# A change to a kernel

A Trainium2 kernel in Tile. Each change is traced through the code before it is run; then its result is given, and at the end why.

## The inputs

From the reference program:

~~~python
D_MODEL = 1024
BATCH = 1
SEQ = 512
DEPTH = 1
GRID_W = 64
CTX_LEN = 256
HG_HEADS = 4
HG_HEAD_DIM = 128
HG_WIDTH = HG_HEADS * HG_HEAD_DIM
DN_HEADS = 4
DN_HEAD_DIM = 128
DN_WIDTH = DN_HEADS * DN_HEAD_DIM
MIX_WIDTH = HG_WIDTH + DN_WIDTH
HG_CHUNK = 32
DN_CHUNK = 64
CONV_SIZE = 3
N_GROUPS = 4
EXPERTS_PER_GROUP = 4
N_EXPERTS = N_GROUPS * EXPERTS_PER_GROUP
TOP_K_IN_GROUP = 2
EXPERT_FF = 512
NORM_EPS = 1e-6
IN_SPLITS = [HG_WIDTH] * 5 + [DN_WIDTH] * 4 + [DN_HEADS] * 4
IN_COLS = sum(IN_SPLITS)
DEPTH_2 = 2
HEAD_DIM = 64
ROPE_THETA = 10000.0
Q_BLOCK = 128
EPS = 1e-6
N_MOD = 6
DIFF_HEADS = 4
DIFF_QK_DIM = HEAD_DIM
DIFF_V_DIM = 2 * HEAD_DIM
GQA_Q_HEADS = 8
GQA_KV_HEADS = 2
GQA_GROUP = GQA_Q_HEADS // GQA_KV_HEADS
ATTN_IN = DIFF_HEADS * (4 * DIFF_QK_DIM + DIFF_V_DIM) + (GQA_Q_HEADS + 2 * GQA_KV_HEADS) * HEAD_DIM
ATTN_OUT = DIFF_HEADS * DIFF_V_DIM + GQA_Q_HEADS * HEAD_DIM
SGU_DIM = D_MODEL
SGU_GROUPS = 4
SGU_CHUNK = 128
FFN_DIM = 2816
CONV_W = 3
def setup_inputs(seed=0):
    out = dict(first_inputs(seed))
    for name, value in second_inputs(seed + 1).items():
        if name != "x":
            out[name + "_2"] = value
    return out
def setup_inputs(seed=0):
    import zlib
    import numpy as np
    out = dict(_drawn_inputs(seed))
    spreads = {}
    factors = {'ctx': 3.984,
     'c_ctx': 6.634,
     'norm1_w': 7.722,
     'norm2_w': 6.238,
     'hg_norm_w': 8.0,
     'dn_norm_w': 8.0,
     'b_group': 8.0,
     'b_expert': 29.238,
     'final_norm_w': 2.741,
     'diff_lq1_2': 22.328,
     'diff_lq2_2': 3.477,
     'diff_lk2_2': 2.988,
     'diff_subln_2': 13.068,
     'gqa_q_norm_2': 8.0,
     'gqa_k_norm_2': 8.0,
     'sgu_b_s_2': 7.483,
     'ffn_conv_b_2': 19.026,
     'ffn_norm_2': 3.804,
     'diff_lk1_2': 8.0,
     'sgu_v_norm_2': 6.918}
    for name, (base, spread) in spreads.items():
        noise = np.random.default_rng([zlib.crc32(name.encode()), seed]).standard_normal(out[name].shape)
        drawn = base * np.exp(spread * noise) if base else spread * noise
        out[name] = jnp.asarray(drawn.astype(out[name].dtype))
    for name, factor in factors.items():
        out[name] = (out[name] * factor).astype(out[name].dtype)
    return out
~~~

## The kernel

This version passes the check below. Parts that the changes do not touch are left out, as marked.

~~~python
import math
from contextlib import ExitStack, contextmanager
from itertools import chain
import numpy as np
import concourse.bass as bass
import concourse.tile as tile
from concourse.bass import ds
from concourse import mybir
F32 = mybir.dt.float32
F32R = mybir.dt.float32r
BF16 = mybir.dt.bfloat16
I32 = mybir.dt.int32
# ... lines 13 to 16 left out
AX = mybir.AxisListType
PSUM = bass.MemoryType.PSUM
P = 128
D = 1024
KD = 8
T = 512
# ... lines 23 to 25 left out
def const_arrays():
    cst = {}
    cst["ident"] = np.eye(P, dtype=np.float32)
# ... lines 29 to 41 left out
    for k, v in cst.items():
        v = v.reshape(P, -1)
        names[k] = (off, v.shape[1])
        cols.append(v)
        off += v.shape[1]
    return names, np.ascontiguousarray(np.concatenate(cols, axis=1), dtype=np.float32)
CST_NAMES, CST = const_arrays()
def rope_tables():
    inv = (np.float32(10000.0) ** (-np.arange(16, dtype=np.float32) / np.float32(16))).astype(np.float32)
    tok = np.arange(T)
    ang = np.concatenate([(tok // 64)[:, None].astype(np.float32) * inv,
                          (tok % 64)[:, None].astype(np.float32) * inv], axis=1).astype(np.float32)
    cos, sin = np.cos(ang), np.sin(ang)
    toks = lambda a: a.reshape(4, P, -1).transpose(1, 0, 2)
    return np.concatenate([toks(a).reshape(P, -1) for a in (np.repeat(cos, 2, axis=1), sin, -sin)], axis=1)
# ... lines 57 to 75 left out
SB = np.ascontiguousarray(SM.sum(axis=1)[:, :7].reshape(P, -1))
SM = np.ascontiguousarray(SM[:, :, 2:7].reshape(P, -1))
VEC_ROWS = [
    ("c", 8), ("c_ctx", 8), ("c_2", 8), ("c_ctx_2", 8), ("norm1_w", 8), ("norm2_w", 8),
    ("final_norm_w", 8), ("mix_norm_2", 16), ("ffn_norm_2", 16), ("final_norm_2", 8),
    ("b_mod", 48), ("ada_b_2", 96), ("dn_conv_w", 108), ("ffn_conv_b_2", 88), ("ffn_conv_w_2", 264), ("sgu_b_s_2", 4),
# ... lines 82 to 88 left out
def vec_layout(inputs):
    return np.concatenate([np.asarray(inputs[n]).reshape(-1, P) for n, _ in VEC_ROWS]).T
def feature_major(a):
    return np.asarray(a)[0].T.reshape(KD, P, -1).transpose(1, 0, 2)
def router_layout(inputs):
# ... lines 94 to 97 left out
    b = np.concatenate([np.asarray(inputs[n]).reshape(1, -1) for n in ("b_group", "b_expert")], axis=1)
    return w.reshape(P, -1), b
def in_turn(parts, most, every, fill=None, newest=False):
    parts, active, turn, more = iter(parts), [], 0, True
    while active or more:
        if more and len(active) < most and turn % every == 0 or not active:
            part = next(parts, None)
            more = part is not None
            if more:
                active.append(part)
# ... lines 108 to 111 left out
        next(fill or iter(()), None)
    for _ in fill or ():
        pass
# ... lines 115 to 119 left out
def half_speed(steps):
    for _ in steps:
# ... lines 122 to 124 left out
class Kern:
    def __init__(self, ctx, tc, aps):
        self.tc, self.nc, self.aps = tc, tc.nc, aps
# ... lines 128 to 130 left out
        self.sp = pool("sp", 2)
        self.ps = pool("ps", 3, space=PSUM)
# ... lines 133 to 155 left out
    def pool(self, name, bufs=1, **k):
        return self.scope.enter_context(self.tc.tile_pool(name=name, bufs=bufs, side=self.side, **k))
# ... lines 158 to 164 left out
    def consts(self):
        nc = self.nc
        cst = self.cp.tile([P, CST.shape[1]], F32, name="cst")
        self.ident = cst[:, 0:P]
# ... lines 169 to 181 left out
    def router(self):
        nc = self.nc
        self.wr = self.cp.tile([P, KD, 32], F32, name="wr")
        nc.sync.dma_start(self.wr, self.aps["wr"].rearrange("p (k c) -> p k c", c=32))
# ... lines 186 to 193 left out
    def vectors(self):
        self.vflat = self.cp.tile([P, VEC_COLS], F32, name="vec")
        for cols in (slice(0, 32), slice(32, VEC_COLS)):
            self.nc.sync.dma_start(self.vflat[:, cols], self.aps["vec"][:, cols])
            yield
    def vec(self, name, a=0, b=None):
        o = VEC_OFF[name]
        rows = dict(VEC_ROWS)[name]
        return self.vflat[:, o + a:o + (rows if b is None else b)]
    def silu_cols(self, name, name2):
        nc = self.nc
        cc = self.cp.tile([P, KD, 32], F32, name="cc_" + name)
        nc.vector.memset(cc, 0.0)
        for j, nme in enumerate((name, name2)):
            if nme:
                nc.scalar.activation(cc[:, :, j], self.vec(nme), AF.Silu)
        return cc
    def matvec_steps(self, cc, w, bias, out, chunks, pool=None, bufs=2, mm=False):
        nc = self.nc
        todo = iter([(ch, half) for ch in chunks for half in range(2)])
        def load():
            ch, half = next(todo, (0, None))
            if half is None:
                return None
            raw = (pool or self.wp).tile([P, 2048], F32, name="wraw", bufs=bufs).rearrange("p (k c) -> p k c", c=512)
            self.loaded = nc.sync.dma_start(raw, w[half * 512:half * 512 + 512, ch * 512:ch * 512 + 512]
                                            .rearrange("(k p) c -> p k c", p=P))
            return raw
        raws = [load() for _ in range(bufs)]
        yield
        for ch in chunks:
            bank = lambda shape: self.mmp.tile(shape, F32, name="mm") if mm else \
                self.ps.tile(shape, F32, name="aux", tag="aux")
            pt = bank([P, 512])
            for half in range(2):
                raw = raws.pop(0)
                for k in range(4):
                    nc.tensor.matmul(pt[32 * k:32 * k + 32, :], cc[:, half * 4 + k, :], raw[:, k, :],
                                     start=half == 0, stop=half == 1, tile_position=(0, 32 * k))
                raws.append(load())
            ev = self.sp.tile([P, T], F32, name="sq", tag=f"sq{T}", bufs=3)
            nc.scalar.copy(ev, pt)
            yield
            tr = bank([P, 4, P])
            for s in range(4):
                nc.tensor.transpose(tr[:, s, :], ev[:, s * P:s * P + P], self.ident)
            red = self.sp.tile([P, 4, 2], F32, name="mred")
            nc.vector.tensor_reduce(red, tr.rearrange("p s (g r) -> p s r g", r=32)[:, :, 0:2, :],
                                    axis=AX.X, op=ALU.add)
            nc.vector.tensor_add(out[:, ch * 4:ch * 4 + 4, :], red,
                                 bias[:, ch * 4:ch * 4 + 4].unsqueeze(2).to_broadcast([P, 4, 2]))
# ... lines 245 to 252 stand in the diff
                                  .rearrange("(k p) c -> p k c", p=P))
                for k in range(nk):
                    c = cc[:, k0 + k, 0:1]
                    if k0 + k == 0:
# ... lines 257 to 269 stand in the diff
        accs = accs or []
        if k == 0:
            acc = pool.tile([P, t], F32, name="ssum", tag=f"ssum{t}", bufs=1)
            nc.scalar.activation(acc, src, AF.Square)
            return [acc]
        if k < few or ts.start in (None, 0):
            sq = pool.tile([P, t], F32, name="sq", tag=f"sq{t}", bufs=9 - few)
        if k < few:
            nc.scalar.activation(sq, src, AF.Square)
            nc.gpsimd.tensor_add(accs[0], accs[0], sq)
            return accs
        if ts.start in (None, 0):
            accs = accs + [sq]
        nc.scalar.activation(accs[k - few + 1][:, ts], src, AF.Square)
        return accs
    def msq(self, accs, j0, nt, eps=EPS):
        nc = self.nc
        m = len(accs)
        p = self.ps.tile([P, nt, m], F32, name="aux", tag="aux")
        for i, a in enumerate(accs):
            for j in range(nt):
                nc.tensor.matmul(p[:, j, i:i + 1], a[:, (j0 + j) * P:(j0 + j + 1) * P], self.ones[:, 0:1],
                                 start=True, stop=True)
        r = self.sp.tile([P, nt], F32, name="rrt", bufs=4)
        nc.vector.tensor_reduce(r, p, axis=AX.X, op=ALU.add)
        nc.vector.tensor_scalar(r, r, 1.0 / D, eps, op0=ALU.mult, op1=ALU.add)
        return r
    def pow_half(self, r):
        self.nc.gpsimd.tensor_tensor(r, r, self.mhalf[:, :r.shape[-1]], op=ALU.pow)
    def spread(self, r):
        nt = r.shape[1]
        b = self.ps.tile([P, nt, P], F32, name="aux", tag="aux")
        for j in range(nt):
            self.nc.tensor.transpose(b[:, j, :], r[:, j:j + 1].to_broadcast([P, P]), self.ident)
        return b.rearrange("p a b -> p (a b)")
    def rstd(self, accs, j0, nt):
# ... lines 306 to 310 left out
    def rstds_of_two(self, p):
        nc = self.nc
        rr = self.sp.tile([P, 2, 4], F32, name="rr2")
# ... lines 314 to 324 left out
    def norm_mod(self, h, src, bs, w, mod, jsh, jsc, r):
        nc = self.nc
        hi, lo = h
        a = self.sp.tile([P, KD], F32, name="nma")
        nc.vector.scalar_tensor_tensor(a, mod[:, jsc * 8:jsc * 8 + 8, r], 1.0, w, op0=ALU.add, op1=ALU.mult)
        with self.phase():
            tp = self.pool("nm", 4)
            for i, b in enumerate(bs):
                ts = slice(i * 256, i * 256 + 256)
                for k in range(KD):
                    tmp = tp.tile([P, 256], F32, name="nmt")
                    nc.vector.scalar_tensor_tensor(tmp, src[:, k, ts], a[:, k:k + 1], b, op0=ALU.mult, op1=ALU.mult)
                    sh = mod[:, jsh * 8 + k, r:r + 1]
                    nc.scalar.activation(hi[:, k, ts], tmp, AF.Identity, bias=sh)
                    nc.vector.scalar_tensor_tensor(lo[:, k, ts], tmp, sh, hi[:, k, ts].bitcast(F32),
# ... lines 340 to 362 left out
    def unit(self, w, k0, nk, cols):
# ... lines 364 to 367 left out
        for k in range(0, nk, step):
# ... lines 369 to 376 left out
            pieces.append((k, m, v(hi), v(lo)))
# ... lines 378 to 383 left out
    def residual(self, x, gate, ob, p, ts=slice(None)):
        self.added = self.nc.vector.scalar_tensor_tensor(x[:, ob, ts], p, gate[:, ob, 0:1], x[:, ob, ts], op0=ALU.mult, op1=ALU.add)
    def gemm_feat(self, w, k0, nk, cols, h, t, halves=False):
        hhi, hlo = h
        ncb = sum(c[1] for c in cols) // P
        ps = [self.mmp.tile([P, t], F32, name="mm") for _ in range(ncb)]
        pieces = self.unit(w, k0, nk, cols)
        for ts in (slice(0, t // 2), slice(t // 2, t)) if halves else (slice(0, t),):
            for kp, m, whi, wlo in pieces:
                for cb in range(ncb):
                    cs = slice(cb * P, cb * P + P)
                    for k in range(m):
                        self.mm3(ps[cb][:, ts], whi[:, k, cs], wlo[:, k, cs], hhi[:, kp + k, ts], hlo[:, kp + k, ts],
                                 kp + k == 0, kp + k == nk - 1)
        return ps
    def out_proj(self, w, ahis, alos, x, gate, last=True, lead=None):
        nk_all = len(ahis)
        acc, bs = None, []
        for oc in range(4):
            p = [self.mmp.tile([P, T], F32, name="mm") for _ in range(2)]
# ... lines 404 to 409 left out
            for ts in halves:
                for k0, m, whi, wlo in pieces:
                    for cb in range(2):
                        for k in range(m):
                            kk = k0 + k
                            self.mm3(p[cb][:, ts], whi[:, k, cb * P:cb * P + P], wlo[:, k, cb * P:cb * P + P],
                                     ahis[kk][:, ts], alos[kk][:, ts], kk == 0, kk == nk_all - 1)
                for cb in range(2):
                    ob = oc * 2 + cb
                    self.residual(x, gate, ob, p[cb][:, ts], ts)
                    if last:
                        acc = self.ssq_add(acc, x[:, ob, ts], ob, T, ts=ts)
                if len(halves) > 1:
                    bs.append(self.rstd(acc, ts.start // P, 2))
        return bs
    def proj_tok(self, w, c0, n, hs, halves=False):
        todo = []
        for h, nt, evac in hs:
            for j0 in range(0, nt, 2):
                todo.append((h, j0, evac, self.mmp.tile([P, 2, n], F32, name="mm")))
        pieces = self.unit(w, 0, KD, [(c0, n)])
        order = [(a, b) for a in todo for b in pieces] if halves else [(a, b) for b in pieces for a in todo]
        for ((hhi, hlo), j0, evac, p), (kp, m, whi, wlo) in order:
            for j in range(2):
                ts = slice((j0 + j) * P, (j0 + j + 1) * P)
                for k in range(m):
                    kk = kp + k
                    self.mm3(p[:, j, :], hhi[:, kk, ts], hlo[:, kk, ts], whi[:, k, :n], wlo[:, k, :n],
# ... lines 438 to 440 left out
    def proj_tok_steps(self, w, cols, h, nt, evac):
# ... lines 442 to 444 left out
        for j0 in range(0, nt, 2):
            p = self.mmp.tile([P, 2, n], F32, name="mm")
            for kp, m, whi, wlo in pieces:
                for j in range(2):
                    ts = slice((j0 + j) * P, (j0 + j + 1) * P)
                    for k in range(m):
                        kk = kp + k
                        self.mm3(p[:, j, :], hhi[:, kk, ts], hlo[:, kk, ts], whi[:, k, :], wlo[:, k, :],
# ... lines 453 to 459 left out
    def to_feature(self, blocks, nt, h, w, done=()):
# ... lines 461 to 463 left out
        for b, src in enumerate(blocks):
# ... lines 465 to 467 left out
            if b not in done:
                p = self.ps.tile([P, nt, P], F32, name="aux", tag="aux")
                for j in range(nt):
                    nc.tensor.transpose(p[:, j, :], src[:, j, :], self.ident)
# ... lines 472 to 474 left out
            his.append(hi)
            los.append(lo)
# ... lines 477 to 481 left out
    def tok_into(self, dst, h, w, c0, func=AF.Copy):
        nc = self.nc
        for half in range(2):
            def ev(j, ps):
                nc.scalar.activation(dst[:, j:j + 2, half * 256:half * 256 + 256], ps, func)
            self.proj_tok(w, c0 + half * 256, 256, [(h, dst.shape[1], ev)])
    def forget_into(self, pool, p, k, lf=None, hi=None, lo=None):
# ... lines 489 to 494 left out
        nc.scalar.activation(t, t, AF.Ln, bias=1.0)
# ... lines 496 to 501 left out
    def hg_first(self, cp, hc, h, w, t, s0):
        nc = self.nc
        v = cp.tile([P, 2, 512], F32, name="cv")
        for d in range(2):
# ... lines 506 to 508 left out
            for half in range(2):
                hs = slice(half * 256, half * 256 + 256)
                self.proj_tok(w, 1536 + 512 * d + half * 256, 256,
                              [(hc, 2, lambda j, ps: self.forget_into(cp, ps, k[:, :, hs], lf[:, :, hs]))])
                yield
            for j in range(2):
                p = self.ps.tile([P, 512], F32, name="aux", tag="aux")
# ... lines 516 to 522 left out
            for half in range(2 - 2 * d):
                def ev(dst):
                    def f(j, ps):
                        nc.scalar.copy(dst[:, j:j + 2, half * 256:half * 256 + 256], ps)
                    return f
                self.proj_tok(w, 512 + half * 256, 256, [(hc, 2, ev(v)), (h, 4, ev(t["v"]))])
                yield
            p = self.ps.tile([P, 4, P], F32, name="aux", tag="aux")
# ... lines 531 to 536 left out
    def hg_gates(self, pool, h, w, t, ox):
        nc = self.nc
        for half in range(2):
            def ev(cb, p):
                nc.scalar.activation(t["kq"][:, half * 2 + cb, 1, :], p, AF.Silu)
            self.proj_feat(w, half * 256, 2, [(h, T, ev)])
            yield
        for half in range(2):
            def evg(j, ps):
                nc.scalar.activation(ox[:, j:j + 2, half * 256:half * 256 + 256], ps, AF.Silu)
            self.proj_tok(w, 1024 + half * 256, 256, [(h, 4, evg)])
            yield
        self.gate_weight(pool, ox, "hg_norm_w")
    def hg_prep(self, pool, h, w, t, heads):
        nc = self.nc
        self.exp_ln()
        for hd in range(4):
# ... lines 554 to 559 left out
            for d in range(2):
                p = self.ps.tile([P, 4, P], F32, name="aux", tag="aux")
                for c in range(4):
                    nc.tensor.transpose(p[:, c, :], kd[:, c, d, :], self.ident)
                nc.scalar.copy(kq[:, 2 * d, :], p.rearrange("p a b -> p (a b)"))
            yield
            for d in range(2):
                p = self.ps.tile([P, 4, P], F32, name="aux", tag="aux")
# ... lines 568 to 575 left out
            p = self.ps.tile([P, 4], F32, name="aux", tag="aux")
# ... lines 577 to 601 left out
    def hg_core(self, ready, s0, ox, fill=None):
# ... lines 603 to 605 left out
        sp = self.pool("hgs", 1, space=PSUM)
# ... lines 607 to 612 left out
        def head(h):
            if h not in heads:
# ... lines 615 to 618 left out
                for c in range(4):
                    nc.scalar.mul(v["att"][:, c, :], self.ident, v["dg"][:, c:c + 1])
            return heads[h]
        def finish(h):
            v = head(h)
            sq = cp.tile([P, 4, 2, P], F32, name="hss", bufs=1)
            for i in range(4):
                for d in range(2):
                    s, c = s0[:, d, h, :], i if d == 0 else 3 - i
                    nc.scalar.copy(sq[:, c, d, :], s)
                    if i < 3:
                        p = self.ps.tile([P, P], F32, name="aux", tag="aux")
# ... lines 631 to 633 left out
            po = self.ps.tile([P, 4, P], F32, name="aux", tag="aux")
# ... lines 635 to 639 left out
        def unit(h, pair, l0):
# ... lines 641 to 666 left out
            psm = sp.tile([P, 2, 2, P], F32, name="hS")
# ... lines 668 to 677 left out
        in_turn((unit(h, pair, l0) for h in range(4) for pair in range(2) for l0 in (0, 2, 4, 6)), 4, 1, fill)
    def dn_ab(self, pool, ab, nt):
# ... lines 680 to 693 left out
        nc.scalar.activation(t, t, AF.Ln, bias=1.0)
# ... lines 695 to 700 left out
        p = self.ps.tile([P, 5, nt * 8], F32, name="aux", tag="aux")
# ... lines 702 to 715 left out
    def proj_ab(self, pool, w, h, t):
# ... lines 717 to 723 left out
        p = self.ps.tile([P, nt, P], F32, name="aux", tag="aux")
        for j in range(nt):
            nc.tensor.transpose(p[:, j, :], tmp[:, j * P:j * P + P], self.ident)
        nc.vector.tensor_copy(ab, p[:, :, P - 16:])
        return ab
    def conv_tok(self, pool, dst, y, blk, nt, norm, scale=1.0):
        nc = self.nc
        nc.scalar.activation(y, y, AF.Silu)
        p = self.ps.tile([P, nt, P], F32, name="aux", tag="aux")
        for j in range(nt):
            nc.tensor.transpose(p[:, j, :], y[:, j * P:j * P + P], self.ident)
# ... lines 735 to 740 left out
        nc.vector.tensor_reduce(ss, sq, axis=AX.X, op=ALU.add)
# ... lines 742 to 745 left out
    def dn_conv(self, pool, w, h, t, which, dst, lat):
        nc = self.nc
        for half in range(2):
            def ev(cb, p):
                b = which * 4 + half * 2 + cb
                tap = lambda i, j: self.vec("dn_conv_w", (i * 3 + j) * 12 + b, (i * 3 + j) * 12 + b + 1)
                y = pool.tile([P, t], F32, name="cvy", bufs=3)
                nc.scalar.activation(y, p, AF.Identity, scale=tap(1, 1), bias=0.0)
# ... lines 754 to 770 left out
                hd = half * 2 + cb
                self.conv_tok(pool, dst[:, :, hd * P:hd * P + P], y, b, t // P, which < 2,
                              P ** -0.5 if which == 0 else 1.0)
            self.proj_feat(w, 2560 + which * 512 + half * 256, 2, [(h, t, ev)])
            yield
    def back_feature(self, dst, src, nt):
        nc = self.nc
        for h in range(4):
            p = self.ps.tile([P, nt, P], F32, name="aux", tag="aux")
            for j in range(nt):
                nc.tensor.transpose(p[:, j, :], src[:, j, h * P:h * P + P], self.ident)
# ... lines 782 to 784 left out
    def dn_chunk(self, pool, d, c, x, ab, s, po, finish=None, zero=False, last=False):
# ... lines 786 to 793 left out
        aux = lambda: self.ps.tile(full, F32, name="aux", tag="aux")
# ... lines 795 to 798 left out
        def tr4(p, src):
            for h in range(4):
                nc.tensor.transpose(p[:, h, :], src[:, h, :], self.ident)
# ... lines 802 to 807 left out
        p = aux()
# ... lines 809 to 829 left out
        p = aux()
# ... lines 831 to 841 left out
        after_a = nc.gpsimd.tensor_sub(a, a, self.ident.unsqueeze(1).to_broadcast(full))
        for l in range(5, -1, -1):
            yield
            p = aux()
# ... lines 846 to 875 left out
        if po is not None:
            nc.gpsimd.tensor_mul(e, e, x["qk", c][d])
            p = aux()
# ... lines 879 to 921 left out
    def dn_consts(self, pool):
        nc = self.nc
        self.identb = pool.tile([P, P], BF16, name="identb")
        nc.vector.tensor_copy(self.identb, self.ident)
        self.ident16 = pool.tile([P, P], F16, name="ident16")
        nc.vector.tensor_copy(self.ident16, self.ident)
# ... lines 928 to 951 left out
    def dn_proj(self, st, h, w, ox, spilled):
# ... lines 953 to 955 left out
        with self.phase():
# ... lines 957 to 959 left out
            for i, n in ((1, "k"), (0, "q"), (2, "v")):
                for _ in self.dn_conv(tp, w, h, T, i, x[n], True):
# ... lines 962 to 968 left out
    def dn_core(self, op, xc, x, ab, s0, ox, fill=None):
# ... lines 970 to 980 left out
        for i in range(4):
            for d in range(2):
                c = i if d == 0 else 3 - i
                chunks.append(self.dn_chunk(cp, d, c, x, ab, s0[:, d], o[:, c], None if i < 2 else
                                            lambda c=c: finish(c), False, i == 3))
        chunks[NG] = first(chunks[NG])
        in_turn(iter(chunks), 5, 3, fill)
    def first_max(self, pool, v, n, name):
        nc = self.nc
        m = pool.tile([P, 4], F32, name=name + "m")
        nc.vector.tensor_reduce(m, v, axis=AX.X, op=ALU.max)
# ... lines 992 to 995 left out
        nc.vector.tensor_reduce(rm, r, axis=AX.X, op=ALU.max)
# ... lines 997 to 999 left out
    def slot_onehot(self, pool, posm, name, bufs=2):
# ... lines 1001 to 1007 left out
    def gather_slots(self, pool, oh, hh, name):
# ... lines 1009 to 1011 left out
        for k in range(KD):
            if k % 2 == 0:
                x.append(pool.tile([P, 2, 2, n, P], F32R, name=name + "xg", bufs=4))
            p = self.ps.tile([P, 2, n * P], F32, name="aux", tag="aux")
# ... lines 1016 to 1022 left out
    def hidden(self, pool, x, i, wg, wu, bufs=2):
        nc = self.nc
        pp = []
        for w in (wg, wu):
# ... lines 1027 to 1035 left out
            pp.append(p)
# ... lines 1037 to 1041 left out
    def turned(self, pool, a, bufs=2):
        nc = self.nc
        p = self.ps.tile([P, 4, P], F32, name="aux", tag="aux")
        for k in range(4):
            nc.tensor.transpose(p[:, k, :], a[:, k * P:k * P + P], self.ident)
# ... lines 1047 to 1050 left out
    def down(self, pool, a, wd, ysd, slot, bufs=2):
        nc = self.nc
        ahi, alo = a
        py = [self.mmp.tile([P, 512], F32, name="mm") for _ in range(2)]
# ... lines 1055 to 1063 left out
        nc.gpsimd.indirect_dma_start(out=ysd, out_offset=bass.IndirectOffsetOnAxis(ap=slot[0], axis=0), in_=y,
                                     in_offset=None, compute_op=ALU.add)
    def slot_rows(self, pool, oh, tw, name):
        nc = self.nc
        n = oh.shape[2]
        p = self.ps.tile([P, n * P], F32, name="aux", tag="aux")
        for j in range(4):
            nc.tensor.matmul(p[:3 * n, :], tw[:, j].rearrange("p e c -> p (e c)"), oh[:, j].rearrange("p n s -> p (n s)"),
                             start=j == 0, stop=j == 3)
        s = pool.tile([P, n * P], F32, name=name + "rs")
        nc.vector.tensor_copy(s[:3 * n, :], p[:3 * n, :])
        p = self.ps.tile([P, n, 3 * n], F32, name="aux", tag="aux")
        for i in range(n):
            nc.tensor.transpose(p[:, i, :], s[:3 * n, i * P:i * P + P], self.ident[:3 * n, :3 * n])
        out = []
        for i in range(n):
            v = p[:, i, 3 * i:3 * i + 3]
            w = pool.tile([P, 2], F32, name=name + "rw", bufs=4)
            nc.vector.tensor_scalar(w[:, 1:2], v[:, 0:1], 0.0, self.c["part"], op0=ALU.is_equal, op1=ALU.mult)
            row = pool.tile([P, 1], I32, name=name + "ri", bufs=4)
            nc.vector.scalar_tensor_tensor(row, v[:, 0:1], float(T), w[:, 1:2], op0=ALU.add, op1=ALU.add)
            nc.vector.tensor_reduce(w[:, 0:1], v[:, 1:3], axis=AX.X, op=ALU.add)
            out.append((row, w[:, 0:1]))
        return out
    def moe(self, dp, hhi, late, ysd, x, bs, mod, fill):
        nc, tc = self.nc, self.tc
        self.side = "right"
        rp = self.pool("route", 1)
        mvstack = ExitStack()
        fill = fill(mvstack.enter_context(tc.tile_pool(name="mv", bufs=1)))
        next(fill)
        lg = rp.tile([P, 4, 32], F32, name="lg")
        hh = [hhi, rp.tile([P, 4, D], F32R, name="htlo")]
        with self.phase():
            hp = self.pool("moeh", 1)
            a = self.sp.tile([P, KD], F32, name="nma")
            nc.vector.scalar_tensor_tensor(a, mod[:, 32:40, 0], 1.0, self.vec("norm2_w"), op0=ALU.add, op1=ALU.mult)
# ... lines 1101 to 1113 stand in the diff
                        nc.tensor.transpose(p[:, j, k % 2, :], h[:, j * P:j * P + P], self.ident)
# ... lines 1115 to 1120 stand in the diff
            for j in range(4):
                nc.tensor.transpose(p[:, j, :], ev[:, j * P:j * P + P], self.ident)
            nc.vector.tensor_reduce(lg, p.rearrange("p j (g c) -> p j c g", c=32), axis=AX.X, op=ALU.add)
            nc.vector.tensor_add(lg[:, :, 0:20], lg[:, :, 0:20], self.br.unsqueeze(1).to_broadcast([P, 4, 20]))
        for _ in fill:
            pass
        mvstack.close()
        gl = lg[:, :, 0:4]
        el = lg[:, :, 4:20].rearrange("p j (g e) -> p j g e", e=4)
        s4, s44 = [P, 4, 4], [P, 4, 4, 4]
        gm, goh = self.first_max(rp, gl, 4, "g")
        ge = rp.tile(s4, F32, name="ge")
        nc.vector.tensor_sub(ge, gl, gm.unsqueeze(2).to_broadcast(s4))
        nc.scalar.activation(ge, ge, AF.Exp)
        gw = rp.tile([P, 4], F32, name="gw")
        nc.vector.tensor_reduce(gw, ge, axis=AX.X, op=ALU.add)
        nc.vector.reciprocal(gw, gw)
        t44 = rp.tile(s44, F32, name="t44")
        nc.vector.tensor_mul(t44, el, goh.unsqueeze(3).to_broadcast(s44))
        eg = rp.tile(s4, F32, name="eg")
        nc.vector.tensor_reduce(eg, t44.rearrange("p j g e -> p j e g"), axis=AX.X, op=ALU.add)
        m1, o1 = self.first_max(rp, eg, 4, "e1")
        nc.vector.scalar_tensor_tensor(eg, o1, -3e38, eg, op0=ALU.mult, op1=ALU.add)
        m2, o2 = self.first_max(rp, eg, 4, "e2")
        wt = rp.tile([P, 2, 4], F32, name="wt")
        nc.vector.tensor_sub(m2, m2, m1)
        nc.scalar.activation(m2, m2, AF.Exp)
        nc.vector.tensor_scalar(m1, m2, 1.0, None, op0=ALU.add)
        nc.vector.reciprocal(m1, m1)
        nc.vector.tensor_mul(wt[:, 0, :], m1, gw)
        nc.vector.tensor_mul(wt[:, 1, :], wt[:, 0, :], m2)
        e12 = rp.tile([P, 2, 4, 16], F32, name="e12")
        for c, o in enumerate((o1, o2)):
            nc.vector.tensor_mul(e12[:, c].rearrange("p j (g e) -> p j g e", e=4),
                                 goh.unsqueeze(3).to_broadcast(s44), o.unsqueeze(2).to_broadcast(s44))
        mm = rp.tile([P, 4, 16], F32, name="mmask")
        nc.vector.tensor_add(mm, e12[:, 0], e12[:, 1])
        p = self.ps.tile([P, 2, 64], F32, name="aux", tag="aux")
# ... lines 1159 to 1181 left out
        nc.vector.tensor_reduce(nov, fl, axis=AX.XY, op=ALU.add)
# ... lines 1183 to 1194 left out
        with self.phase():
# ... lines 1196 to 1203 left out
            *_, a = self.hidden(ep, xg, 0, w("w_gate", 0), w("w_up", 0))
            for e in range(16):
# ... lines 1206 to 1216 left out
                if steps:
                    *_, a = steps
# ... lines 1219 to 1222 left out
    def moe_add(self, pool, sums, ysd, x, gate, w):
# ... lines 1224 to 1231 left out
        for k in range(KD):
            p = self.ps.tile([P, 4, P], F32, name="aux", tag="aux")
            for j in range(4):
                nc.tensor.transpose(p[:, j, :], ys[:, j, k * P:k * P + P], self.ident)
# ... lines 1236 to 1240 left out
    def moe_overflow(self, dp, hh, ysd, tw, posm, ovl):
# ... lines 1242 to 1245 left out
        with tc.If(nov > 0), self.phase():
# ... lines 1247 to 1254 left out
            with tc.For_i(0, nov) as i, self.phase():
# ... lines 1256 to 1267 left out
                *_, a = self.hidden(lp, x, 0, w("w_gate"), w("w_up"), 1)
# ... lines 1269 to 1283 left out
    def head_rms(self, pool, x, nt, nh, w):
        nc = self.nc
        for j in range(nt):
# ... lines 1287 to 1289 left out
            nc.vector.tensor_reduce(ss, sq, axis=AX.X, op=ALU.add)
# ... lines 1291 to 1293 left out
    def stack(self, pool, src, nt, both, name, bufs=4):
# ... lines 1295 to 1301 left out
        for b in range(1 + both):
            o = pool.tile([P, nt * P], F32R, name=f"{name}{b}", bufs=bufs)
            for j0 in range(0, nt, 4):
                n = min(4, nt - j0)
                p = self.ps.tile([P, n, P], F32, name="aux", tag="aux")
                for j in range(n):
                    nc.tensor.transpose(p[:, j, :], st[:, j0 + j, b:b + 2, :].bitcast(F32), self.ident)
                (nc.vector.tensor_copy if b else nc.scalar.copy)(o[:, j0 * P:(j0 + n) * P],
                                                                p.rearrange("p a b -> p (a b)"))
            outs.append(o)
# ... lines 1312 to 1320 left out
    def softmax_exp(self, pool, s, ssum):
        nc = self.nc
        m = pool.tile([P, 1], F32, name="smax", bufs=6)
        nc.vector.tensor_reduce(m, s[:, :768], axis=AX.X, op=ALU.max, negate=True)
        p = pool.tile([P, 768], F32, name="pexp", bufs=6)
        nc.scalar.activation(p, s[:, :768], AF.Exp, bias=m, accum_out=ssum)
        return p
    def transpose_p(self, pool, p):
        nc = self.nc
        pt = pool.tile([P, 6, P], F32, name="pT", bufs=4)
        for a, n in ((0, 3), (3, 3)):
            tp = self.ps.tile([P, n, P], F32, name="aux", tag="aux")
            for j in range(n):
                nc.tensor.transpose(tp[:, j, :], p[:, (a + j) * P:(a + j + 1) * P], self.ident)
# ... lines 1335 to 1381 left out
    def attention_core(self, t):
# ... lines 1383 to 1395 left out
        nc.vector.tensor_reduce(ls, lp, axis=AX.X, op=ALU.add)
# ... lines 1397 to 1416 left out
        def unit(n, qt):
# ... lines 1418 to 1446 left out
            for k in range(6):
                for j, pt in enumerate(pts):
                    nc.tensor.matmul(av[j * 64:j * 64 + 64, qt, :], hd["v"][:, k, :], pt[:, k, :],
                                     start=k == 0, stop=k == 5, tile_position=(0, j * 64))
# ... lines 1451 to 1453 left out
    def gqa_out(self, pool, o, av, sm):
        nc = self.nc
        nc.vector.reciprocal(sm, sm)
        p = self.ps.tile([P, 4, P], F32, name="aux", tag="aux")
        for j in range(4):
            for i in range(2):
                nc.tensor.matmul(p[i * 64:i * 64 + 64, j, :], sm[:, j, i:i + 1].to_broadcast([P, 64]), self.ident,
                                 start=True, stop=True, tile_position=(0, i * 64))
        nc.scalar.copy(o, p)
        nc.vector.tensor_mul(o, o, av)
    def diff_out(self, pool, o, i, av, sm, sub):
# ... lines 1465 to 1474 left out
        nc.vector.tensor_reduce(ss, sq, axis=AX.X, op=ALU.add)
# ... lines 1476 to 1482 left out
    def sgu(self, x, h, hz, gate):
# ... lines 1484 to 1491 left out
        p = self.ps.tile([P, 4, P], F32, name="aux", tag="aux")
        for g in range(4):
            nc.tensor.transpose(p[:, g, :], ws[:, g, :], self.ident)
# ... lines 1495 to 1506 left out
        for j in range(nt):
            v = z[:, j, D:]
            nc.vector.scalar_tensor_tensor(v, v, rs[:, j:j + 1], vn, op0=ALU.mult, op1=ALU.mult)
            for half in range(2):
                p = self.ps.tile([P, 2, 256], F32, name="aux", tag="aux")
                for g in range(2):
                    gg = half * 2 + g
                    nc.tensor.matmul(p[:, g, :], wst[:, gg, :], z[:, j, D + gg * 256:D + gg * 256 + 256],
                                     start=True, stop=True)
                for g in range(2):
                    gg = half * 2 + g
                    u = z[:, j, gg * 256:gg * 256 + 256]
                    nc.vector.scalar_tensor_tensor(u, p[:, g, :], self.vec("sgu_b_s_2", gg, gg + 1), u,
# ... lines 1520 to 1523 left out
    def conv_ffn(self, l, x, h, gate, fill=iter(())):
# ... lines 1525 to 1528 left out
        acc = None
        for half in range(2):
            ahis, alos = [], []
            nblk = 11
            f0 = half * nblk
            f = f0
            while f < f0 + nblk:
                nb = min(2, f0 + nblk - f)
                sil = []
                units = [[(f * P, nb * P)], [(FFN + f * P, nb * P)]] if nb == 2 else \
                    [[(f * P, P), (FFN + f * P, P)]]
                for ui, cols in enumerate(units):
                    pair = self.gemm_feat(wu, 0, KD, cols, h, T, f + ui == 0)
                    for cb in range(2):
                        isg = (ui == 0) if nb == 2 else (cb == 0)
                        fb = f + (cb if nb == 2 else 0)
                        p = pair[cb]
                        gb = fb + (0 if isg else 22)
                        cw = [self.vec("ffn_conv_w_2", l * 132 + tap * 44 + gb, l * 132 + tap * 44 + gb + 1)
                              for tap in range(3)]
                        cb_ = self.vec("ffn_conv_b_2", l * 44 + gb, l * 44 + gb + 1)
                        y = fp.tile([P, T], F32, name="cy", bufs=4)
                        nc.scalar.activation(y, p, AF.Identity, scale=cw[1], bias=cb_)
                        nc.vector.scalar_tensor_tensor(y[:, 1:], p[:, :T - 1], cw[0], y[:, 1:],
                                                       op0=ALU.mult, op1=ALU.add)
                        nc.vector.scalar_tensor_tensor(y[:, :T - 1], p[:, 1:], cw[2], y[:, :T - 1],
                                                       op0=ALU.mult, op1=ALU.add)
                        if isg:
                            sg = fp.tile([P, T], F32, name="csg", bufs=3)
                            nc.scalar.activation(sg, y, AF.Silu)
                            sil.append(sg)
                        else:
                            sg = sil[cb if nb == 2 else 0]
                            nc.gpsimd.tensor_mul(y, y, sg)
                            ahi = fp.tile([P, T], F32R, name="ahi", bufs=12)
                            alo = fp.tile([P, T], F32R, name="alo", bufs=12)
                            self.split(ahi, alo, y)
                            ahis.append(ahi)
                            alos.append(alo)
# ... lines 1568 to 1573 stand in the diff
        x = name if pool is self.sp else pool.tile([P, KD, t], F32, name=name)
        acc = None
        for k in range(0, KD, 2):
            self.nc.sync.dma_start(x[:, k:k + 2, :], src[:, k:k + 2, :])
            for i in range(2):
                acc = self.ssq_add(acc, x[:, k + i, :], k + i, t, pool)
        return x, acc
    def final_out(self, x, bs, w, out):
        nc = self.nc
        for i, b in enumerate(bs):
            ts = slice(i * 256, i * 256 + 256)
            for k in range(KD):
                nc.scalar.mul(x[:, k, ts], x[:, k, ts], w[:, k:k + 1])
            for k, n in ((0, 2), (2, 2), (4, 2), (6, 2)):
                xk = x[:, k:k + n, ts]
                with ExitStack() as after:
                    if i == 0 and k >= 4:
                        after.enter_context(self.tc.issue_after(self.added.ins))
                    nc.vector.tensor_mul(xk, xk, b.unsqueeze(1).to_broadcast([P, n, 256]))
                nc.sync.dma_start(out[:, k:k + n, ts], xk)
def build(tc, aps):
    nc = tc.nc
    with ExitStack() as ctx:
        K = Kern(ctx, tc, aps)
        vectors = K.vectors()
        consts = K.consts()
        next(vectors)
        next(consts)
        cc = K.silu_cols("c", "c_ctx")
        cc2 = K.silu_cols("c_2", "c_ctx_2")
        mod, mod0, mod1 = (K.cp.tile([P, 48, 2], F32, name=f"mod{n}") for n in range(3))
        ada0 = lambda f, chunks, *a: f(cc2, aps["ada_w_2"][0], K.vec("ada_b_2", 0, 48), mod0, chunks, *a)
        w = aps["w_in"][0]
        n1 = K.vec("norm1_w")
        sd = ctx.enter_context(tc.tile_pool(name="spill", bufs=1, space=bass.MemoryType.DRAM))
        dnd = {n: sd.tile([P, a, b], F32, name="dn" + n) for n, a, b in (("k", 2, 512), ("v", 2, 512), ("kT", 4, TC))}
        hcd = [sd.tile([P, KD, TC], F32, name="hcd" + n) for n in ("hi", "lo")]
        ysd = sd.tile([T + P, D], F32, name="ysd")
        mn = K.vec("mix_norm_2", 0, 8)
        with K.phase():
            mp = K.pool("mix")
            oxh = mp.tile([P, 4, 512], F32, name="oxh")
            with ExitStack() as hstack:
                h = K.new_h(hstack.enter_context(tc.tile_pool(name="h", bufs=1, side="right")))
                with K.phase():
                    hgp = K.pool("hgp")
                    hs0 = hgp.tile([P, 2, 4, P], F32, name="hs0")
                    t = {"v": hgp.tile([P, 4, 512], F32, name="hgv"), "kq": hgp.tile([P, 4, 3, T], F32, name="hgkq")}
                    with K.phase(4, 3):
                        hc = K.new_h(K.pool("hpc"), TC)
                        K.side = "right"
                        with K.phase():
                            xp = K.pool("xp")
                            with K.phase():
                                wm = K.matvec_steps(cc, aps["w_mod"][0], K.vec("b_mod"), mod, range(4), K.pool("mv"), 4)
                                next(wm)
                                xc, accc = K.load_x(xp, aps["ctx"], TC, "xcT")
                                next(consts)
                                next(vectors)
                                for _ in range(4):
                                    next(wm)
                                r = K.msq(accc, 0, 2)
                                K.pow_half(r)
                                for _ in wm:
                                    pass
                            K.norm_mod(hc, xc, [K.spread(r)], n1, mod, 0, 1, 1)
                        with K.phase():
                            K.side = None
                            K.split_on = [(None, None)]
                            first = K.hg_first(K.pool("hgc"), hc, h, w, t, hs0)
                            K.side = "right"
                            with tc.issue_after(K.loaded.ins):
                                next(first)
                                next(first)
                                x, acc = K.load_x(K.sp, aps["x"], T, t["kq"].rearrange("p h c t -> p (h c) t")[:, 0:KD, :])
                            K.norm_mod(h, x, K.rstds(acc, T), n1, mod, 0, 1, 0)
                            with tc.issue_after(K.loaded.ins):
# ... lines 1651 to 1657 stand in the diff
                                pass
                        K.split_on = [(None, None), (None, nc.gpsimd)]
                        with K.phase():
                            wm = K.matvec_on_dve(K.pool("mv"), cc, aps["w_mod"][0], K.vec("b_mod"), mod, range(7, 12))
                            tp = K.pool("dct")
                            lat = K.hg_gates(tp, h, w, t, oxh)
                            for _ in K.dn_ctx(mp, tp, hc, w, dnd):
                                next(lat, None)
                                next(wm, None)
                            for _ in chain(lat, wm):
                                pass
                    K.split_on = [(None, None)]
                    with K.phase(2, 2, 0):
                        heads = {}
                        prep = K.hg_prep(K.pool("hgt"), h, w, t, heads)
                        def ready(i):
                            while i not in heads:
                                next(prep)
                            return heads[i]
                        ready(0)
                        K.hg_core(ready, hs0, oxh, half_speed(prep))
                op = K.pool("mix2")
                oxd = op.tile([P, 4, 512], F32, name="oxd")
                dstack = ExitStack()
                st = dstack.enter_context(tc.tile_pool(name="dst", bufs=1))
                ds0 = st.tile([P, 2, 4, P], F32, name="ds0")
                K.dn_consts(st)
                with K.phase(4):
                    xc, x, ab = K.dn_proj(st, h, w, oxd, dnd)
                    K.split_on = [(None, None)]
            with K.phase(5, 0):
                K.dn_core(op, xc, x, ab, ds0, oxd, ada0(K.matvec_steps, (0, 1, 2, 3, 4, 6, 7, 8, 9)))
            dstack.close()
            xp = ctx.enter_context(tc.tile_pool(name="xp", bufs=1, side="right"))
            x = K.reload(xp.tile([P, KD, T], F32, name="xT"), aps["x"])
            with K.phase(4):
# ... lines 1694 to 1704 left out
                bs = K.out_proj(aps["w_out"][0], his, los, x, mod[:, 16:24, :], lead=lead)
# ... lines 1706 to 1713 left out
        with K.phase():
            K.wlp = K.pool("wl", 4)
            with K.phase(5, 0, 4):
                K.moe(sd, hhi, reload_hc, ysd, x, bs, mod, lambda pool: ada0(K.matvec_steps, range(5, 6), pool, 2, True))
            qp, st = right(qstack, "qst"), right(astack, "astore")
            with K.phase(4, 0, 1):
                hl = K.pool("hp")
                K.side = "right"
                with K.phase():
                    fn = K.vec("final_norm_w")
                    sums = K.pool("sums", space=PSUM).tile([P, 4, 2], F32, name="sums")
                    with K.phase():
                        K.moe_add(K.pool("ysp"), sums, ysd, x, mod[:, 40:48, :], fn)
                    K.side = None
                    bx, bs = K.rstds_of_two(sums)
                    wn = K.sp.tile([P, KD], F32, name="wn")
# ... lines 1730 to 1737 left out
        with K.phase(4):
# ... lines 1739 to 1744 left out
            for l, mod in enumerate((mod0, mod1)):
                if l == 1:
                    h = K.norm_mod(K.new_h(hp), x, bs, K.vec("mix_norm_2", 8, 16), mod, 0, 1, 0)
                    with K.phase():
                        bs = K.sgu(x, h, K.new_h(K.pool("hz")), mod[:, 16:24, :])
                h = K.norm_mod(K.new_h(hp), x, bs, K.vec("ffn_norm_2", 8 * l, 8 * l + 8), mod, 3, 4, 0)
                with K.phase():
                    mv = K.pool("mv")
                    fill = chain(*(K.matvec_on_dve(mv, cc2, aps["ada_w_2"][i], K.vec("ada_b_2", 48 * i, 48 * i + 48), m, chs, 2, 4)
                                   for i, m, chs in ((0, mod0, range(10, 12)), (1, mod1, range(12)))))
                    K.split_on = [(None, None), (None, None if l else nc.gpsimd)]
                    bs = K.conv_ffn(l, x, h, mod[:, 40:48, :], iter(()) if l else fill)
                    K.split_on = [(None, None)]
            K.final_out(x, bs, K.vec("final_norm_2"), aps["out"])
_INS = ["w_mod", "w_in", "w_out", "hg_norm_w", "dn_a_log", "dn_dt_bias", "dn_norm_w", "w_gate", "w_up", "w_down", "ada_w_2", "attn_w_in_2", "attn_w_out_2", "diff_lq1_2",
        "diff_lk1_2", "diff_lq2_2", "diff_lk2_2", "diff_subln_2", "gqa_q_norm_2", "gqa_k_norm_2", "sgu_w_in_2",
        "sgu_v_norm_2", "sgu_w_s_2", "sgu_w_out_2", "ffn_w_up_2", "ffn_w_down_2"]
def arrays_of(inputs):
    a = {n: inputs[n] for n in _INS}
    a["vec"] = vec_layout(inputs)
    a["wr"], a["br"] = router_layout(inputs)
# ... lines 1766 to 1768 left out
def kernel(**inputs):
# ... lines 1770 to 1772 left out
    arrays, aps = {}, {}
    for name, a in arrays_of(inputs).items():
        arrays[f"in_{name}_dram"] = a
        aps[name] = nc.dram_tensor(f"in_{name}_dram", a.shape, mybir.dt.from_np(a.dtype), kind="ExternalInput").ap()
    aps["out"] = nc.dram_tensor("out_0_dram", (P, KD, T), F32, kind="ExternalOutput").ap()
# ... lines 1778 to 1781 left out
~~~

## The check

Each version is built for the chip and then run in the instruction-level simulator with its race detector on. The run must end, and the outputs must be finite and agree with the reference within bounds. A version can fail by a data race, a semaphore race, a deadlock, NaN or inf, wrong values, a read of memory that it has not written, or a refusal by the build. The simulator fills memory that was never written with NaN and refuses most reads of bytes that still belong to an earlier tile. Tile gives a tile its slot at its first write; tiles of one tag take their slots in the order in which the code first writes them, while other ready work may be reordered; a deadlock over slots is found when the kernel is built. The race detector takes semaphore waits and drains, with what follows from them, as order. Queue order serves between TensorE's matmuls and transposes, except in the row-tile case below; on another engine it does not order a compute instruction's write after an earlier compute instruction's read, whatever the distance. It also counts as data races, when nothing orders them, two engines on one PSUM bank and 32-partition quadrant, reads included; two matmuls from different row tiles of one tiling mode into one bank and quadrant; and two Pool instructions in which different Q7 cores both read or both write the same 16 partitions, the cores being counted from each operand's start partition. A wait on an engine's compute instruction covers its earlier compute instructions. Most reads of SBUF or PSUM bytes last written under another tensor's name are refused, padding included.

## Change 1, to the kernel above

~~~diff
--- before.py
+++ after.py
@@ -245,8 +245,19 @@
             yield
     def matvec_on_dve(self, pool, cc, w, bias, out, chunks, nk=2, bufs=3):
         nc = self.nc
+        def total(ch, acc):
+            p = self.ps.tile([P, 4, P], F32, name="aux", tag="aux")
+            for s in range(4):
+                nc.tensor.transpose(p[:, s, :], acc[:, s * P:s * P + P], self.ident)
+            red = self.sp.tile([P, 4, 2], F32, name="mred")[:, :, 0]
+            nc.vector.tensor_reduce(red, p, axis=AX.X, op=ALU.add)
+            nc.vector.tensor_add(out[:, ch * 4:ch * 4 + 4, 0], red, bias[:, ch * 4:ch * 4 + 4])
+        before = None
         for ch in chunks:
-            acc = pool.tile([P, 512], F32, name="mva")
+            if before:
+                total(*before)
+            acc = pool.tile([P, 512], F32, name="mva", bufs=2)
+            before = ch, acc
             for k0 in range(0, KD, nk):
                 raw = pool.tile([P, nk, 512], F32, name="mvr", bufs=bufs)
                 nc.sync.dma_start(raw, w[k0 * P:(k0 + nk) * P, ch * 512:ch * 512 + 512]
@@ -257,13 +268,9 @@
                         nc.vector.tensor_scalar(acc, raw[:, k, :], c, None, op0=ALU.mult)
                     else:
                         nc.vector.scalar_tensor_tensor(acc, raw[:, k, :], c, acc, op0=ALU.mult, op1=ALU.add)
-            p = self.ps.tile([P, 4, P], F32, name="aux", tag="aux")
-            for s in range(4):
-                nc.tensor.transpose(p[:, s, :], acc[:, s * P:s * P + P], self.ident)
-            red = self.sp.tile([P, 4, 2], F32, name="mred")[:, :, 0]
-            nc.vector.tensor_reduce(red, p, axis=AX.X, op=ALU.add)
-            nc.vector.tensor_add(out[:, ch * 4:ch * 4 + 4, 0], red, bias[:, ch * 4:ch * 4 + 4])
-            yield
+            yield
+        total(*before)
+        yield
     def ssq_add(self, accs, src, k, t, pool=None, ts=slice(None), few=6):
         nc = self.nc
         pool = pool or self.sp
@@ -1101,13 +1108,12 @@
             plg = self.mmp.tile([P, T], F32, name="mm")
             for i, b in enumerate(bs):
                 j0, ts = 2 * i, slice(i * 256, i * 256 + 256)
+                four = []
                 for k in range(KD):
                     h = hp.tile([P, 256], F32, name="moeh", bufs=8)
+                    four.append(h)
                     nc.vector.scalar_tensor_tensor(h, x[:, k, ts], a[:, k:k + 1], b, op0=ALU.mult, op1=ALU.mult)
                     nc.scalar.activation(h, h, AF.Identity, bias=mod[:, 24 + k, 0:1])
-                    g = k % 4
-                    nc.tensor.matmul(plg[32 * g:32 * g + 32, ts], self.wr[:, k, :], h, start=k < 4, stop=k >= 4,
-                                     tile_position=(0, 32 * g))
                     if k % 2 == 0:
                         p = self.mmp.tile([P, 2, 2, P], F32, name="mm")
                     for j in range(2):
@@ -1115,6 +1121,10 @@
                     if k % 2:
                         at = lambda t: t[:, j0:j0 + 2, (k - 1) * P:(k + 1) * P]
                         self.split(at(hh[0]), at(hh[1]), p.rearrange("p j k e -> p j (k e)"))
+                    if k % 4 == 3:
+                        for g in range(4):
+                            nc.tensor.matmul(plg[32 * g:32 * g + 32, ts], self.wr[:, k - 3 + g, :], four[k - 3 + g],
+                                             start=k < 4, stop=k >= 4, tile_position=(0, 32 * g))
             ev = self.sp.tile([P, T], F32, name="sq", tag=f"sq{T}", bufs=3)
             nc.scalar.copy(ev, plg)
             p = self.ps.tile([P, 4, P], F32, name="aux", tag="aux")
@@ -1568,6 +1578,9 @@
                 f += nb
                 for _ in range(1 + (f < 8)):
                     next(fill, None)
+            if half:
+                for _ in fill:
+                    pass
             bs = self.out_proj(wd[f0 * P:(f0 + nblk) * P], ahis, alos, x, gate, half == 1)
         return bs
     def load_x(self, pool, src, t, name):
@@ -1651,7 +1664,7 @@
                                 K.router()
                                 next(first)
                             K.side = None
-                            wm = K.matvec_on_dve(K.pool("mv"), cc, aps["w_mod"][0], K.vec("b_mod"), mod, range(4, 7))
+                            wm = K.matvec_on_dve(K.pool("mv"), cc, aps["w_mod"][0], K.vec("b_mod"), mod, range(4, 7), 1, 5)
                             for _ in first:
                                 next(wm, None)
                             for _ in wm:
~~~

### Trace

1. The diff, in order.
   - Hunk 1, `matvec_on_dve`: the transpose, reduce and add tail moves into `total(ch, acc)`, called at the start of the following chunk. Tag `mva` gets `bufs=2`. It touches aux PSUM, `mred` and `out` columns.
   - Hunk 2: the old tail goes, a `yield` stands after each chunk's accumulation, then a last `total` and one more `yield`.
   - Hunks 3 and 4, `moe`: the router matmuls into `plg` are grouped in fours at k=3 and k=7, reading `four[...]`.
   - Hunk 5, `conv_ffn`: in the second half, `fill` is drained before `out_proj`.
   - Hunk 6: range(4, 7) gets `nk=1, bufs=5`.

2. `matvec_on_dve` by hand for range(4, 7).
   - Trip ch=4: `before` is None, acc A is written by eight steps. `if k0 + k == 0` uses `tensor_scalar`, which overwrites, so no stale byte is read. Yield.
   - Trip ch=5: `total(4, A)` transposes A's four blocks into p [P,4,128] fp32, exactly 2048 bytes or one bank. The reduce over X gives [P,4], added to bias columns 16 to 19 and written to `out[:, 16:20, 0]`. Then acc B.
   - Trip ch=6: `total(5, B)`, then a third acc, which takes A's slot. A's last readers are the transposes of `total(4, A)`, written earlier, so the release precedes the new first write. Yield.
   - After the loop: `total(6, ...)` and a yield.
   `before` is a non-empty tuple, so `if before:` is true. All three columns groups are summed exactly once.

3. Can the closure `total` take a wrong `ch` or `acc`? Both arrive as parameters from `before = ch, acc`, set after the call for the earlier chunk. The index cannot slip by one.

4. The yield count rises from n to n+1, so is every generator run to its end?
   - range(4, 7): `for _ in first: next(wm, None)` is followed by `for _ in wm:` with `pass`. Drained inside its phase.
   - range(7, 12): `for _ in chain(lat, wm): pass` drains it before the `mv` pool's phase ends. `mod` columns 28 to 47 are therefore written.
   - `conv_ffn` at l=0 needs counting, since its calls are bounded.

5. Counting `conv_ffn` at l=0. In the first half f becomes 2, 4, 6, 8, 10, 11, giving 2+2+2+1+1+1 = 9 calls. In the second half f becomes 13, 15, 17, 19, 21, 22, giving 6. The sum is 15. The chain now yields 3 for range(10, 12) and 13 for range(12), 16 in all. The 15th call stops at the twelfth yield of the second generator, after accumulating chunk 11 and before `total(11)`. Left there, `mod1` columns 44 to 47 would be unwritten, which the simulator would expose as NaN in l=1's gate. The added `if half: for _ in fill: pass` resumes that generator, runs `total(11, acc)` and reaches the end. That places the write before `bs = self.out_proj(...)`, and well before l=1.

6. Earlier in the same layer, `out_proj` of half 0 reads the gate `mod[:, 40:48, :]` of `mod0`, which is chunks 10 and 11. Call 1 accumulates 10, call 2 totals 10 and accumulates 11, call 3 totals 11. Nine calls happen before half 0's `out_proj`, so the gate is written first in code order and Tile sees a read after a write. The residual uses `gate[:, ob, 0:1]`, column 0, the only one `total` writes.

7. At l=1, `iter(())` is passed and the drain does nothing. The loop sits at the level of the `while`, under `for half`, so `half == 0` skips it.

8. The second generator shares pool `mv` and tag `mva` with the first. Chunk 11 of mod0 is totalled before chunk 0 of mod1 allocates, since the chain starts the second generator only after the first ends. Two slots suffice.

9. Could the deferral lock the aux slots? Each `total` allocates one aux tile and reads it fully before returning, so no aux tile of this generator lives across a yield. The held object is acc, in SBUF, and its release depends only on earlier accumulations and an aux slot. Whether `dn_ctx` keeps aux tiles over its yields is in left-out lines; a step still adds at most one aux tile, as before.

10. `nk=1, bufs=5`: `for k0 in range(0, KD, 1)` gives `w[k0*P:(k0+1)*P, ...]` rearranged to [P,1,512], matching raw [P,1,512]. The inner loop has k=0 only, and `c = cc[:, k0, 0:1]`. Eight loads per chunk rotate over five slots, each freed by one DVE instruction. Bytes: 5×2048 + 2×2048 = 14336, against 3×4096 + 2048 = 14336. No growth. The other two sites grow by 2048 bytes per partition; their totals cannot be formed from the printed lines.

11. `moe` by hand, i=0. k=0 to 3 append four h tiles. At k=3 g runs 0 to 3: `self.wr[:, 0 + g, :]` with `four[g]`, `start=True, stop=False`. At k=7: `self.wr[:, 4 + g, :]` with `four[4 + g]`, `start=False, stop=True`. The old mapping k%4 = g is reproduced. For i=1 `four` is a fresh list, so index 4+g stays with the current half.

12. Does a start clear an open group's bits? By the Trainium skill on PSUM, `first_mm` clears the 2 KiB bank on the quadrants written. Quadrant g gets its start and then its stop for i=0, both before i=1's start there; at i=1 the columns 0:256 lose bits but keep data. The four starts at k=3 are in four different quadrants. No group is cut.

13. Four matmuls now stand side by side. Positions are `(0, 32 * g)`: different column tiles, one row tile, and disjoint quadrants of the bank. The skill's collision between TensorE writes concerns different row tiles, so none arises. The lhsT [128,32] and moving h [128,256] remain fp32.

14. h lifetime: `bufs=8` per half equals eight allocations. h0 of i=1 needs i=0's h0, whose last reader is the k=3 matmul, already written. Even the most held tiles are four, so nothing cycles. ScalarE finished h through a tracked write before PE reads.

15. `plg` now gets its first write at k=3, after the p tiles of k=0 and k=2. Those are freed by `self.split` at k=1 and k=3. Split for k=3 comes before the plg matmuls in code. Two `mm` slots would be enough. `fill` is not advanced in this loop, only after `nc.scalar.copy(ev, plg)`, so its own `mm` tiles do not wait on a reader written later.

16. Weighing. The riskiest new access is the l=1 read of `mod1` columns 44 to 47, closed by the drain `if half: for _ in fill: pass`. Rounding order is the same in both rewrites. What remains open is 2 KiB of SBUF at two sites whose totals are not printed. The forecast is that this version passes, with a refusal for space as the main alternative.

Verdict before the run: it passes the check (chance of passing: 88 in 100).

### Result

The version passed the check. It also gave the right result on a Trainium2 chip.

## Why change 1 passed

A near version read memory that it had not written, or went out of bounds:

~~~text
RuntimeError: Attempt to read data for sbuf tensor mod2_81 (id: 12) accessed memory that's uninitialized
~~~

From that version to this one:

~~~diff
--- before.py
+++ after.py
@@ -1579,4 +1579,7 @@
                 for _ in range(1 + (f < 8)):
                     next(fill, None)
+            if half:
+                for _ in fill:
+                    pass
             bs = self.out_proj(wd[f0 * P:(f0 + nblk) * P], ahis, alos, x, gate, half == 1)
         return bs
~~~

The weakest place is the bounded driving of `fill` in `conv_ffn` at l=0. `next(fill, None)` runs 2+2+2+1+1+1 = 9 times in the first half and 6 times in the second, 15 in all. With the total deferred, `range(10, 12)` yields 3 times and `range(12)` 13 times, 16 in all. Before the change they yielded 2+12 = 14 times, each after its own reduction, so 15 calls sufficed.

The fifteenth call now stops after chunk 11 of `mod1` is accumulated, before the closing `total(*before)`. Without a drain, `out[:, 44:48, 0]` stays unwritten, and l=1 reads it as the gate `mod[:, 40:48, :]` in `residual`. The added `for _ in fill` under `if half:` resumes the generator before the second `out_proj`, which writes those columns.

The near version differs only by these lines, and its message names `mod2_81`: `name=f"mod{n}"` gives the third tile, Python's `mod1`, the name mod2. The deciding rule, that a generator runs only as far as it is advanced, comes from the code. The refusal of unwritten bytes comes from the message.

The trace in hindsight. Step 5 decided it: 15 calls against 16 yields, closed by the drain; the recount agrees.

Two details are false. Step 5 says "the simulator would expose as NaN"; the near run was stopped by a refused read of uninitialized memory. Step 15 says `fill` is advanced "only after `nc.scalar.copy(ev, plg)`"; `next(fill)` also stands before the loop, though in `matvec_steps` that call only issues loads and takes no `mm` tile.

The pass settles the open space doubt of steps 10 and 16, and the aux slot doubt of step 9, which rested on the left-out body of `dn_ctx`.

To carry over. When work in a generator is deferred past its yield, recount the yields against every bounded series of `next` calls, and check that something drains the last piece before its result is read.
